# A change to a kernel

A Trainium2 kernel in Tile. Each change is traced through the code before it is run; then its result is given, and at the end why.

## The inputs

From the reference program:

~~~python
D_MODEL = 1024
BATCH = 1
SEQ = 256
DEPTH = 1
POOL_WINDOWS = (2, 4, 8, 16)
POOL_GROUPS = len(POOL_WINDOWS)
POOL_WIDTH = D_MODEL // 2
POOL_GROUP_DIM = POOL_WIDTH // POOL_GROUPS
ATTN_HEADS = 8
HEAD_DIM = 64
ATTN_WIDTH = ATTN_HEADS * HEAD_DIM
MOBA_BLOCK = 256
MOBA_TOPK = 3
MOBA_Q_CHUNK = 64
ROPE_THETA = 500000.0
ROT_DIM = HEAD_DIM // 4
N_BRANCHES = 2
IN_PROJ_WIDTH = POOL_WIDTH + 3 * ATTN_WIDTH + N_BRANCHES * D_MODEL
PEER_HEADS = 8
PEER_NKEYS = 128
PEER_EXPERTS = PEER_NKEYS * PEER_NKEYS
PEER_QDIM = 256
PEER_HALF = PEER_QDIM // 2
PEER_TOPK = 16
PEER_TOKEN_CHUNK = 128
EPS = 1e-6
NEG = -1e30
CHUNK = 64
N_HEADS_A = 8
N_HEADS_B = 8
D_A = N_HEADS_A * HEAD_DIM
D_B = N_HEADS_B * HEAD_DIM
D_MIX = D_A + D_B
N_LEFT_CHUNKS = 8
BAND_CHUNKS = N_LEFT_CHUNKS + 1
REL_CLIP = 128
Q_BLOCK = 128
D_FF = 2816
CONV_WIDTH = 3
LN_EPS = 1e-5
DEEPNORM_ALPHA = (2.0 * DEPTH) ** 0.25
DEEPNORM_BETA = (8.0 * DEPTH) ** -0.25
PROJ_COLS = 3 * D_A + N_HEADS_A + 3 * D_B
def setup_inputs(seed=0):
    out = dict(first_inputs(seed))
    for name, value in second_inputs(seed + 1).items():
        if name != "x":
            out[name + "_2"] = value
    return out
def setup_inputs(seed=0):
    import zlib
    import numpy as np
    out = dict(_drawn_inputs(seed))
    spreads = {}
    factors = {'b_ada': 4.549,
     'norm_mix_g': 8.0,
     'pool_scale': 3.049,
     'norm_ffn_g': 18.483,
     'norm_final_g': 2.731,
     'b_forget_2': 37.784,
     'rel_bias_2': 3.541,
     'ln1_b_2': 2.828,
     'conv_b_2': 6.493,
     'ln2_b_2': 2.839}
    for name, (base, spread) in spreads.items():
        noise = np.random.default_rng([zlib.crc32(name.encode()), seed]).standard_normal(out[name].shape)
        drawn = base * np.exp(spread * noise) if base else spread * noise
        out[name] = __import__('jax').numpy.asarray(drawn.astype(out[name].dtype))
    for name, factor in factors.items():
        out[name] = (out[name] * factor).astype(out[name].dtype)
    return out
~~~

## The kernel

This version passes the check below. Parts that the changes do not touch are left out, as marked.

~~~python
from contextlib import ExitStack
import concourse.bass as bass
import concourse.tile as tile
from concourse import mybir
from concourse._compat import with_exitstack
F32 = mybir.dt.float32
F32R = mybir.dt.float32r
I32 = mybir.dt.int32
U32 = mybir.dt.uint32
AF = mybir.ActivationFunctionType
OP = mybir.AluOpType
AX = mybir.AxisListType
T, D = 256, 1024
KC = D // 128
NKEY = 128
NH, K = 8, 16
BIG = 1e30
EPS = 1e-6
LN_EPS = 1e-5
ALPHA = 2.0 ** 0.25
D_FF = 2816
FC = D_FF // 128
class Weights:
    def __init__(self, nc, pool, blocks, raw_ahead, split_ahead):
        self.nc, self.pool, self.blocks = nc, pool, blocks
        self.raw_ahead, self.split_ahead = raw_ahead, split_ahead
        self.raw, self.parts, self.ring, self.n_raw, self.n_split = {}, {}, set(), 0, 0
        self.limit, self.queue = len(blocks), nc.sync
    def _tile(self, i, tag, dt, bufs):
        a, b = self.blocks[i][1]
        t = self.pool.tile([128, 1056], dt, tag=tag, name=tag, bufs=bufs)
        return t[:, :a * b].rearrange("p (a b) -> p a b", a=a)
    def _split(self, i):
        raw = self.raw[i]
        if not self.blocks[i][2]:
            self.parts[i] = raw
            return
        hi = self._tile(i, "hi", F32R, self.split_ahead)
        lo = self._tile(i, "lo", F32R, self.split_ahead)
        self.nc.scalar.copy(hi, raw)
        self.nc.vector.tensor_tensor(lo, raw, hi.bitcast(F32), op=OP.subtract)
        self.parts[i] = (hi, lo)
        self.ring.discard(i)
    def place(self, i, t):
        a, b = self.blocks[i][1]
        self.raw[i] = t[:, :a * b].rearrange("p (a b) -> p a b", a=a)
        self.queue.dma_start(self.raw[i], self.blocks[i][0])
    def prefetch(self, upto=None):
        upto = min(len(self.blocks) if upto is None else upto, self.limit)
        while self.n_raw < upto and (self.n_raw in self.raw or len(self.ring) < self.raw_ahead):
            i = self.n_raw
            if i not in self.raw:
                self.raw[i] = self._tile(i, "raw", F32, self.raw_ahead)
                self.queue.dma_start(self.raw[i], self.blocks[i][0])
                self.ring.add(i)
            self.n_raw += 1
    def ensure(self, first, upto):
        self.ring = {i for i in self.ring if i >= first}
        self.prefetch()
        while self.n_split < min(upto, self.n_raw):
            self._split(self.n_split)
            self.n_split += 1
            self.prefetch()
    def get(self, i, ahead=None):
        self.ensure(i, i + (ahead or self.split_ahead))
        return self.parts.pop(i)
class Steps:
    def __init__(self, *gens):
        self.gens = list(gens)
    def run(self, n=1):
        for _ in range(n):
            while self.gens:
                try:
                    next(self.gens[0])
                    break
                except StopIteration:
                    self.gens.pop(0)
    def drain(self):
        while self.gens:
            self.run()
@with_exitstack
def fused_blocks_kernel(ctx: ExitStack, tc: tile.TileContext, a, out: bass.AP):
    nc = tc.nc
    ctx.enter_context(tc.manual_schedule())
    const = ctx.enter_context(tc.tile_pool(name="const", bufs=1))
    big = ctx.enter_context(tc.tile_pool(name="big", bufs=1))
    wpool = ctx.enter_context(tc.tile_pool(name="wpool", bufs=1))
    ps = ctx.enter_context(tc.tile_pool(name="ps", bufs=1, space=bass.MemoryType.PSUM))
    def slot(tag, name, dt=F32):
        return big.tile([128, 2048], dt, tag=tag, name=name)
    def slot3(tag, name, a_, dt=F32):
        return slot(tag, name, dt).rearrange("p (a b) -> p a b", a=a_)
    def mm_tile(name="mm"):
        return ps.tile([128, 512], F32, tag="mm", name=name, bufs=2)
    def aux_tile(name="aux"):
        return ps.tile([128, 512], F32, tag="aux", name=name, bufs=2)
    def mm3(o, lh, ll, rh, rl, first, last):
        nc.tensor.matmul(o, lh, rh, start=first, stop=False)
        nc.tensor.matmul(o, lh, rl, start=False, stop=False)
        nc.tensor.matmul(o, ll, rh, start=False, stop=last)
    def split(hi, lo, src):
        nc.scalar.copy(hi, src)
        nc.vector.tensor_tensor(lo, src, hi.bitcast(F32), op=OP.subtract)
    blocks, W = [], {}
    def block(src, shape, do_split=True):
        blocks.append((src, shape, do_split))
        return len(blocks) - 1
    def cols(key, w, c0, n):
        src = w[:, c0:c0 + n].rearrange("(k p) f -> p k f", p=128)
        W[key] = [block(src[:, k:k + 4], (4, n)) for k in range(0, w.shape[0] // 128, 4)]
    def add_dot(n):
        W["dot", n] = block(a["w_ada_t"][n * 128:(n + 1) * 128].rearrange("p (o f) -> p o f", o=1), (1, 1024), False)
    def add_ada(g, kc, half):
        c0 = g * 2048 + half * 1024
        W["ada", g, kc, half] = block(a["w_ada"][0][kc * 128:(kc + 1) * 128, c0:c0 + 1024]
                                      .rearrange("p (o f) -> p o f", o=2), (2, 512), False)
    def in_block(j, g):
        src = a["w_in"][0][g * 512:(g + 1) * 512, j * 256:(j + 1) * 256].rearrange("(k p) f -> p k f", p=128)
        W.setdefault(("in", j), []).append(block(src, (4, 256)))
    FIRST = (2, 3, 4, 5)
    for g in range(2):
        for kc in range(4 * g, 4 * g + 4):
# ... lines 123 to 131 left out
    for j in range(4):
        for key, name in (("bp", "w_branch_pool"), ("ba", "w_branch_attn")):
            cols((key, j), a[name][0], j * 256, 256)
            add_ada(*later.pop(0))
    for j in range(4):
        cols(("out", j), a["w_out"][0], j * 256, 256)
    for j in range(8):
        cols(("wq", j), a["peer_wq"][0], j * 256, 256)
    in2_order = [1544, 2056, 2568, 1800, 2312, 2824, 256, 768, 1280, 0, 512, 1024]
    for c0 in in2_order:
        cols(("in2", c0), a["w_in_2"][0], c0, 264 if c0 == 1280 else 256)
    w_out2 = a["w_out_2"][0].rearrange("(k p) f -> p k f", p=128)
    for g in (1, 0):
        for j in range(4):
            W["out2", g, j] = block(w_out2[:, 4 * g:4 * g + 4, j * 256:(j + 1) * 256], (4, 256))
    w_up, w_down = a["w_up_2"][0], a["w_down_2"][0]
    for j in range(FC // 2 + 1):
        if j < FC // 2:
            cols(("up", j, 0), w_up, j * 256, 256)
            cols(("up", j, 1), w_up, D_FF + j * 256, 256)
        if j > 0:
            for kc in (2 * j - 2, 2 * j - 1):
                W["down", kc] = block(w_down[kc * 128:(kc + 1) * 128].rearrange("p (o f) -> p o f", o=1), (1, 1024))
    ws = Weights(nc, wpool, blocks, 7, 4)
    side, ada_side = [Steps()], [Steps()]
    def ends(outs, i, kc, n):
        return kc == 0 and i == 0, kc == n - 1 and i == len(outs) - 1
    def token_major(key, acts, outs, steps=(1, 1), shared=True):
        n = len(W[key]) * 4
        for g, i in enumerate(W[key]):
            w = ws.get(i)
            for t, o in enumerate(outs):
                ts = slice(t * 128, (t + 1) * 128)
                for k in range(4):
                    kc = 4 * g + k
                    h, l = acts(kc)
                    mm3(o, h[:, ts], l[:, ts], w[0][:, k, :], w[1][:, k, :], *(ends(outs, t, kc, n) if shared else (kc == 0, kc == n - 1)))
            ada_side[0].run()
            side[0].run(steps[g])
    def feature_major(key, acts, outs, steps=(1, 1)):
        n = len(W[key]) * 4
        for g, i in enumerate(W[key]):
            w = ws.get(i)
            for f, o in enumerate(outs):
                fs = slice(f * 128, (f + 1) * 128)
                for k in range(4):
                    kc = 4 * g + k
                    h, l = acts(kc)
                    mm3(o, w[0][:, k, fs], w[1][:, k, fs], h, l, *ends(outs, f, kc, n))
            ada_side[0].run()
            side[0].run(steps[g])
    def parts(hi, lo):
        return lambda kc: (hi[:, kc, :], lo[:, kc, :])
    def halves(o):
        return [o[:, 0:256], o[:, 256:512]]
    def pair3(o):
        return o.rearrange("p (c t) -> p c t", c=2)
    c_col = const.tile([128, 2, KC], F32, name="c_col")
    nc.sync.dma_start(c_col[:, 0], a["c_t"])
    ada_buf = slot3("A", "ada_buf", 2)
    c_all, ada_out = ada_buf[:, 0], ada_buf[:, 1]
    nc.sync.dma_start(c_all, a["c"].to_broadcast([128, D]))
    xT = slot3("B", "xT", KC)
    nc.sync.dma_start(xT, a["x_t"])
    vcol = const.tile([128, 76], F32, name="vcol")
    nc.sync.dma_start(vcol, a["cols1"])
    ws.prefetch(6)
    ident = const.tile([128, 128], F32, name="ident")
    nc.scalar.dma_start(ident, a["ident"])
    es = ExitStack()
    tmp = es.enter_context(tc.tile_pool(name="tmp1", bufs=2))
    pp = es.enter_context(tc.tile_pool(name="pp1", bufs=1, space=bass.MemoryType.PSUM))
    ones = const.tile([128, 128], F32, name="ones")
    nc.vector.memset(ones, 1.0)
    eps_t = const.tile([128, 2], F32, name="eps_t")
# ... lines 207 to 211 left out
    G_MIX, P_SCALE, G_FFN, G_FIN = 48, 56, 60, 68
    modc = const.tile([128, 48], F32, name="modc")
    def square_sums(o, sq, dcs):
        for dc in dcs:
            for t in range(2):
                nc.tensor.matmul(o[:, t:t + 1], sq[:, dc, t * 128:(t + 1) * 128], ones[:, 0:1],
                                 start=dc == 0 and t == 0, stop=dc == KC - 1 and t == 1)
    def rstd_rows(o, rstd):
        nc.scalar.activation(rstd, o[:, 0:2], AF.Sqrt, bias=eps_t[:, 0:1], scale=1.0 / D)
        nc.vector.reciprocal(rstd, rstd)
        rows = o[:, 128:384]
        for t in range(2):
            nc.tensor.matmul(rows[:, t * 128:(t + 1) * 128], rstd[:, t:t + 1].to_broadcast([128, 128]), ident,
                             start=t == 0, stop=t == 1)
        return rows
    def softmax(tmp, neg):
        mn = tmp.tile([128, 2], F32, tag="mn", name="mn")
        sm = tmp.tile([128, 2], F32, tag="sm", name="sm")
        p = tmp.tile([128, 384], F32, tag="p", name="p", bufs=3)
# ... lines 231 to 240 left out
    def attention(pp, tmp, qT, kT, v, logits, y_hi, y_lo, heads=range(8)):
        p, pts, yp = {}, {}, {}
        for i in range(8 + 3):
            if 0 <= i - 2 < 8:
                h = heads[i - 2]
                pt = pp.tile([128, 384], F32, tag="s", name="pt", bufs=2)
                for n in range(3):
                    nc.tensor.transpose(pt[:, n * 128:(n + 1) * 128], p[h][:, n * 128:(n + 1) * 128], ident)
                pts[h] = tmp.tile([128, 384], F32, tag="pts", name="pts")
                nc.scalar.copy(pts[h], pt)
            if 0 <= i - 3 < 8:
                h = heads[i - 3]
                c, b = h // 2, 64 * (h % 2)
                if b == 0:
                    yp[c] = pp.tile([128, 256], F32, tag="y", name="yp", bufs=1)
# ... lines 256 to 262 left out
            if i < 8:
                h = heads[i]
                c, b = h // 2, 64 * (h % 2)
                sc = pp.tile([128, 384], F32, tag="s", name="sc", bufs=2)
# ... lines 267 to 272 left out
                neg = tmp.tile([128, 384], F32, tag="neg", name="neg")
# ... lines 274 to 277 left out
    rstd = const.tile([128, 2], F32, name="rstd")
    nc.scalar.activation(sq, xT, AF.Square)
    xn = slot3("F", "xn", KC)
    def mod_dot(n):
        w = ws.get(W["dot", n], 1)
        nc.vector.scalar_tensor_tensor(ada_out, w[:, 0], 1.0, c_all, op0=OP.mult, op1=OP.mult, accum_out=modc[:, n:n + 1])
    mod_row = {}
    def modulation():
        for g in (1, 2):
            mp = pp.tile([128, 512], F32, tag="o", name="mp")
            for kc in range(KC):
                for half in range(2):
# ... lines 290 to 294 left out
                    if (kc, half) == (KC - 1, 1):
                        mod_row[g] = tmp.tile([128, 512], F32, tag="modrow", name="modrow", bufs=1)
# ... lines 297 to 300 left out
    def mod_columns(g):
        mt = aux_tile("mt")
        for b in range(4):
            nc.tensor.transpose(mt[:, b * 128:(b + 1) * 128], mod_row[g][:, b * 128:(b + 1) * 128], ident)
        v = mt.rearrange("p (b j r) -> p j b r", b=4, j=4)[:, :, :, 0]
        s = slice(16 * g, 16 * g + 16)
        nc.vector.tensor_tensor(modc[:, s].rearrange("p (j b) -> p j b", j=4), v,
                                vcol[:, s].rearrange("p (j b) -> p j b", j=4), op=OP.add)
    A1 = const.tile([128, KC], F32, name="A1")
    def subtract(lo, full, hi):
        nc.vector.tensor_tensor(lo, full, hi.bitcast(F32), op=OP.subtract)
    def affine_split(his, los, fulls, srcs, scales, biases, between=None):
        last = None
        for hi, lo, f, src, scale, bias in zip(his, los, fulls, srcs, scales, biases):
            nc.scalar.activation(hi, src, AF.Identity, bias=bias, scale=scale)
            nc.vector.tensor_scalar(f, src, scale, bias, op0=OP.mult, op1=OP.add)
            if last:
                subtract(*last)
            last = (lo, f, hi)
            if between:
                next(between, None)
        subtract(*last)
    def blocks_of(t):
        return [t[:, kc, :] for kc in range(KC)]
    def columns(t, c0=0):
        return [t[:, c0 + kc:c0 + kc + 1] for kc in range(KC)]
    hh, hl = slot3("C", "hh", KC, F32R), slot3("D", "hl", KC, F32R)
    full = (tmp.tile([128, 256], F32, tag="mtmp", name="mtmp", bufs=3) for _ in range(KC))
# ... lines 329 to 333 left out
    qk_ps = [mm_tile(), mm_tile()] + [pp.tile([128, 512], F32, tag=tag, name="qk_ps") for tag in ("o", "y")]
    raws = {}
    def rope(j):
        rp = aux_tile("rp")
        nc.tensor.matmul(rp, rot, raws[j], start=True, stop=True)
        t = tmp.tile([128, 2, 256], F32, tag="rtmp", name="rtmp")
        nc.vector.tensor_tensor(t, pair3(rp), cs[:, 1:2, :].to_broadcast([128, 2, 256]), op=OP.mult)
        dst = qk[:, 2 * (j - 2):2 * (j - 2) + 2, :]
        nc.vector.tensor_tensor(dst, pair3(raws[j]), cs[:, 0:1, :].to_broadcast([128, 2, 256]), op=OP.mult)
        nc.vector.tensor_tensor(dst, dst, t, op=OP.add)
    for g in range(2):
        ks = slice(4 * g, 4 * g + 4)
        for kc in range(4 * g, 4 * g + 4):
# ... lines 347 to 360 left out
        if g == 0:
            rot = tmp.tile([128, 128], F32, name="rot", bufs=1)
            nc.scalar.dma_start(rot, a["rot"])
            cs = tmp.tile([128, 2, 256], F32, name="cs", bufs=1)
            nc.scalar.dma_start(cs, a["rope"])
        for j, o in zip(FIRST, qk_ps):
# ... lines 367 to 372 left out
            if g == 1:
                if j > FIRST[0]:
                    rope(j - 1)
                raws[j] = tmp.tile([128, 512], F32, tag="qraw", name="qraw")
                nc.scalar.activation(raws[j], o, AF.Copy, scale=-0.125 if j < 4 else 1.0)
    rope(FIRST[-1])
    cmask = const.tile([128, 384], F32, name="cmask")
# ... lines 380 to 382 left out
    pw = tmp.tile([128, 4, 128], F32, name="pw", bufs=1)
# ... lines 384 to 387 left out
    c_rep = const.tile([128, KC, 32], F32, name="c_rep")
    nc.vector.tensor_copy(c_rep, c_col[:, 0, :, None].to_broadcast([128, KC, 32]))
    ada_side[0] = Steps(modulation())
    def token_block(j, dst):
        o = mm_tile()
        token_major(("in", j), h_parts, halves(o))
        c0 = (j % 2) * 256
        nc.scalar.copy(dst[:, :, c0:c0 + 256], pair3(o))
    token_block(6, vtok)
    token_block(7, vtok)
    class CausalLogits:
        add = None
        @staticmethod
        def finish(h, neg, sc):
            nc.vector.tensor_tensor(neg, sc, cmask, op=OP.add)
    def two_parts(tag, name):
        t = slot3(tag, name, 8, F32R)
        return t[:, 0:4, :], t[:, 4:8, :]
    yh, yl = two_parts("I", "y_moba")
    poh, pol = two_parts("J", "y_pool")
    def pool_steps():
        df = {}
        for i in range(5):
            if i > 0:
                g = i - 1
                o = aux_tile("pl2")
                nc.tensor.matmul(o[:, :256], pw[:, g, :], df[g], start=True, stop=True)
                m = tmp.tile([128, 256], F32, tag="pm", name="pm")
                nc.scalar.activation(m, o[:, :256], AF.Copy, scale=vcol[:, P_SCALE + g:P_SCALE + g + 1])
                split(poh[:, g, :], pol[:, g, :], m)
            if i < 4:
                gs = slice(i * 128, (i + 1) * 128)
                o = aux_tile("pl")
                nc.tensor.matmul(o[:, 0:256], utok[:, 0, gs], band[:, i, 0:256], start=True, stop=False)
                nc.tensor.matmul(o[:, 128:256], utok[:, 1, gs], band[:, i, 256:384], start=False, stop=True)
                df[i] = tmp.tile([128, 256], F32, tag="df", name="df")
                nc.scalar.copy(df[i], o[:, :256])
            yield
    side[0] = Steps(attention(pp, tmp, qT, kT, vtok, CausalLogits, yh, yl), pool_steps())
    token_block(0, utok)
    token_block(1, utok)
    gate = [slot3("E", "gate_p", KC), slot3("F", "gate_a", KC)]
    for j in range(8, 16):
        o = mm_tile()
        feature_major(("in", j), h_parts, halves(o))
        fc, b = (2 * (j - 8)) % 8, (j - 8) // 4
        if j == 11:
            nc.scalar.activation(gate[0][:, 0:6], gate[0][:, 0:6], AF.Sigmoid)
        nc.scalar.activation(gate[b][:, fc:fc + 2, :], pair3(o), AF.Copy if j < 11 else AF.Sigmoid)
    side[0].drain()
    warm = const.tile([128, 1], F32, name="warm")
    nc.scalar.activation(warm, eps_t[:, 0:1], AF.Sqrt)
    mh, ml = slot3("C", "mh", KC, F32R), slot3("D", "ml", KC, F32R)
    for j in range(4):
        m = []
        for n, (key, y) in enumerate((("bp", parts(poh, pol)), ("ba", parts(yh, yl)))):
            o = mm_tile()
            feature_major((key, j), y, halves(o))
            t = tmp.tile([128, 2, 256], F32, tag=f"m{n}", name=f"m{n}")
            nc.vector.tensor_tensor(t, pair3(o), gate[n][:, 2 * j:2 * j + 2], op=OP.mult)
            m.append(t)
        nc.vector.tensor_tensor(m[0], m[0], m[1], op=OP.add)
        split(mh[:, 2 * j:2 * j + 2, :], ml[:, 2 * j:2 * j + 2, :], m[0])
    mod_columns(2)
    A2 = const.tile([128, KC], F32, name="A2")
    nc.vector.scalar_tensor_tensor(A2, modc[:, 32:40], 1.0, vcol[:, G_FFN:G_FFN + 8], op0=OP.add, op1=OP.mult)
    sq2 = slot3("E", "sq2", KC)
    xa = slot3("A", "xa", KC)
    sq_ps = pp.tile([128, 512], F32, tag="y", name="sq_ps2")
    for j in range(4):
        o = mm_tile()
        feature_major(("out", j), parts(mh, ml), halves(o))
        if j:
            square_sums(sq_ps, sq2, (2 * j - 2, 2 * j - 1))
        for f in range(2):
            dc = 2 * j + f
            nc.vector.scalar_tensor_tensor(xT[:, dc, :], o[:, f * 256:(f + 1) * 256], modc[:, 16 + dc:17 + dc],
                                           xT[:, dc, :], op0=OP.mult, op1=OP.add)
            nc.scalar.activation(sq2[:, dc, :], xT[:, dc, :], AF.Square)
            nc.scalar.activation(xa[:, dc, :], xT[:, dc, :], AF.Copy, scale=A2[:, dc:dc + 1])
    square_sums(sq_ps, sq2, (6, 7))
    rs = rstd_rows(sq_ps, rstd)
    h2h, h2l = slot3("C", "h2h", KC, F32R), slot3("D", "h2l", KC, F32R)
    h2T = slot3("F", "h2T", KC)
    rs_sb = tmp.tile([128, 256], F32, name="rs_sb", bufs=1)
    nc.scalar.copy(rs_sb, rs)
    shift2 = columns(modc, 24)
    def h2_rest(kc):
        nc.vector.scalar_tensor_tensor(h2l[:, kc, :], xa[:, kc, :], shift2[kc], h2h[:, kc, :].bitcast(F32),
                                       op0=OP.add, op1=OP.subtract)
    for kc in (2, 4, 6):
        nc.gpsimd.tensor_tensor(xa[:, kc, :], xa[:, kc, :], rs_sb, op=OP.mult)
    for kc in range(KC):
        if kc not in (2, 4, 6):
            nc.vector.tensor_tensor(xa[:, kc, :], xa[:, kc, :], rs, op=OP.mult)
        nc.scalar.activation(h2h[:, kc, :], xa[:, kc, :], AF.Identity, bias=shift2[kc])
        if kc:
            h2_rest(kc - 1)
    h2_rest(KC - 1)
    for kc in range(KC):
        nc.scalar.activation(h2T[:, kc, :], xa[:, kc, :], AF.Identity, bias=shift2[kc])
    es.close()
    es = ExitStack()
    pp = es.enter_context(tc.tile_pool(name="pp2", bufs=1, space=bass.MemoryType.PSUM))
    kp = es.enter_context(tc.tile_pool(name="kp", bufs=2))
    iota16 = const.tile([128, 16], F32, name="iota16")
    nc.gpsimd.iota(iota16, pattern=[[1, 16]], base=0, channel_multiplier=0, allow_small_or_imprecise_dtypes=True)
    scores, experts, gsm = {}, {}, {}
    def queries(h):
        o = mm_tile()
        for g, i in enumerate(W["wq", h]):
            w = ws.get(i)
            for f in range(2):
                fs = slice(f * 128, (f + 1) * 128)
                for k in range(4):
                    kc = 4 * g + k
                    mm3(o[:, f * 256:(f + 1) * 256], w[0][:, k, fs], w[1][:, k, fs], h2h[:, kc, :], h2l[:, kc, :],
                        kc == 0 and f == 0, kc == KC - 1 and f == 1)
            if g == 0:
                yield
        qv = kp.tile([128, 512], F32, tag="qv", name="qv")
        nc.scalar.copy(qv, o)
        yield
        sp = aux_tile("sp")
        for t in range(2):
            for f in range(2):
                nc.tensor.matmul(sp[:, (2 * t + f) * 128:(2 * t + f + 1) * 128],
                                 qv[:, f * 256 + t * 128:f * 256 + t * 128 + 128], keyT[:, 2 * h + f, :],
                                 start=True, stop=True)
        scores[h] = kp.tile([128, 4, 128], F32, tag="scores", name="scores", bufs=8)
        nc.scalar.copy(scores[h], sp.rearrange("p (a b) -> p a b", a=4))
        yield
    def top16(vals, idx, src, scratch):
        nc.vector.max(vals[:, 0:8], src)
        nc.vector.max_index(idx[:, 0:8], vals[:, 0:8], src)
        yield
        nc.vector.match_replace(scratch, vals[:, 0:8], src, -3e38)
        nc.vector.max(vals[:, 8:16], scratch)
        nc.vector.max_index(idx[:, 8:16], vals[:, 8:16], scratch)
        yield
    def topk(t, h):
        s = scores[h][:, 2 * t:2 * t + 2]
        sv = kp.tile([128, 2, K], F32, tag="sv", name="sv")
        si = kp.tile([128, 2, K], U32, tag="si", name="si")
        cv = kp.tile([128, K], F32, tag="cv", name="cv")
        ci = kp.tile([128, K], U32, tag="ci", name="ci")
        scr = kp.tile([128, 256], F32, tag="scr", name="scr", bufs=1)
        for i in range(2):
            yield from top16(sv[:, i], si[:, i], s[:, i], scr[:, :128])
        cand = kp.tile([128, K, K], F32, tag="cand", name="cand", bufs=1)
        nc.vector.tensor_tensor(cand, sv[:, 0, :, None].to_broadcast([128, K, K]),
                                sv[:, 1, None, :].to_broadcast([128, K, K]), op=OP.add)
        flat = cand.rearrange("p a b -> p (a b)")
        sif = kp.tile([128, 2, K], F32, tag="sif", name="sif")
        nc.vector.tensor_copy(sif, si)
        rc = kp.tile([128, 2, K], U32, tag="rc", name="rc")
        rcf = kp.tile([128, 2, K], F32, tag="rcf", name="rcf")
        sel = kp.tile([128, 2, K], F32, tag="sel", name="sel")
        ex = kp.tile([128, K], I32, tag="ex", name="ex", bufs=3)
        experts[t, h] = ex
        def select(k0, n):
            ks = slice(k0, k0 + n)
            nc.vector.tensor_single_scalar(rc[:, 0, ks], ci[:, ks], 4, op=OP.logical_shift_right)
            nc.vector.tensor_single_scalar(rc[:, 1, ks], ci[:, ks], 15, op=OP.bitwise_and)
            nc.vector.tensor_copy(rcf[:, :, ks], rc[:, :, ks])
            yield
            for f in range(2):
                eq = kp.tile([128, K, K], F32, tag="eq", name="eq", bufs=1)
                e = eq[:, 0:n]
                nc.vector.tensor_tensor(e, rcf[:, f, ks, None].to_broadcast([128, n, K]),
                                        iota16[:, None, :].to_broadcast([128, n, K]), op=OP.is_equal)
                nc.vector.tensor_tensor(e, e, sif[:, f, None, :].to_broadcast([128, n, K]), op=OP.mult)
                nc.vector.tensor_reduce(sel[:, f, ks], e, axis=AX.X, op=OP.add)
                yield
            nc.vector.scalar_tensor_tensor(ex[:, ks], sel[:, 0, ks], float(NKEY), sel[:, 1, ks], op0=OP.mult, op1=OP.add)
        best = top16(cv, ci, flat, scr)
        if (t, h) == (0, 0):
            next(best)
            yield from select(0, 8)
            yield
            yield from best
            yield from select(8, 8)
        else:
            yield from best
            yield from select(0, 16)
        ng = kp.tile([128, 1], F32, tag="ng", name="ng")
        nc.vector.tensor_single_scalar(ng, cv[:, 0:1], -1.0, op=OP.mult)
        g = kp.tile([128, K], F32, tag="g", name="g", bufs=3)
        sm = kp.tile([128, 1], F32, tag="gs", name="gs")
        nc.scalar.activation(g, cv, AF.Exp, bias=ng, accum_out=sm)
        nc.vector.reciprocal(sm, sm)
        nc.vector.tensor_scalar(g, g, sm, None, op0=OP.mult)
        gsm[t, h] = g
        yield
    def token_rows(o, src, t, c0, n):
        for i in range(n):
            nc.tensor.transpose(o[:, i * 128:(i + 1) * 128], src[:, c0 + i, t * 128:(t + 1) * 128], ident)
    tags = {"u": ["E", "H", "I"], "v": ["J", "G", "A"]}
    tables = {"u": a["peer_u"][0], "v": a["peer_v"][0]}
    counts, rows = {"u": 0, "v": 0}, {}
    def gather(kind, unit, k):
        if k % 2 == 0:
            rows[kind] = slot3(tags[kind][counts[kind] % 3], kind + "rows", 2)
            counts[kind] += 1
        g = rows[kind][:, k % 2, :]
        nc.gpsimd.indirect_dma_start(out=g, out_offset=None, in_=tables[kind],
                                     in_offset=bass.IndirectOffsetOnAxis(ap=experts[unit][:, k:k + 1], axis=0))
        return g
    gates = slot3("K", "gates", 2)
    gate2, gfin = gates[:, 0], gates[:, 1]
    st = const.tile([128, 4], F32, name="st")
    def finish_tile(t, acc):
        y = slot3("F", "y_peer", 2)
        for n in range(2):
            s = slice(n * 512, (n + 1) * 512)
            x1 = aux_tile()
            token_rows(x1, xT, t, 4 * n, 4)
            nc.vector.tensor_tensor(y[:, 0, s], acc[:, s], gate2[:, s], op=OP.mult)
            nc.vector.tensor_tensor(y[:, 1, s], y[:, 0, s], x1, op=OP.add)
            nc.scalar.activation(y[:, 0, s], y[:, 1, s], AF.Square, accum_out=st[:, n:n + 1])
        nc.vector.tensor_tensor(st[:, 2:3], st[:, 0:1], st[:, 1:2], op=OP.add)
        nc.scalar.activation(st[:, 3:4], st[:, 2:3], AF.Sqrt, bias=eps_t[:, 0:1], scale=1.0 / D)
        nc.vector.reciprocal(st[:, 3:4], st[:, 3:4])
        for n in range(2):
            s = slice(n * 512, (n + 1) * 512)
            nc.vector.scalar_tensor_tensor(xin[:, t, s], y[:, 1, s], st[:, 3:4], gfin[:, s], op0=OP.mult, op1=OP.mult)
            o = aux_tile()
            for i in range(4):
                nc.tensor.transpose(o[:, i * 128:(i + 1) * 128], xin[:, t, (4 * n + i) * 128:(4 * n + i + 1) * 128], ident)
            o4 = o.rearrange("p (a b) -> p a b", a=4)
            hi, lo = (p[:, 4 * n:4 * n + 4, t * 128:(t + 1) * 128] for p in (xh, xl))
            split(hi, lo, o4)
    Steps(queries(0)).drain()
    h2rows = pp.tile([128, 1024], F32, tag="h2", name="h2rows")
    token_rows(h2rows, h2T, 0, 0, KC)
    next_topk = Steps(topk(0, 0), topk(0, 1))
    next_topk.run(8)
    dot = kp.tile([128, 1024], F32, tag="dot", name="dot", bufs=1)
    more_queries = Steps(queries(1))
    units = [(t, h) for t in range(2) for h in range(NH)]
    HK = K // 2
    runs = [(unit, half) for unit in units for half in range(2)]
    wgts = {}
    act = None
    for n, run in enumerate(runs + [None]):
        prev = runs[n - 1] if n else None
        if run:
            unit, half = run
            after = units[n // 2 + 1] if n // 2 + 1 < len(units) else None
            if half == 0:
                act = kp.tile([128, K], F32, tag="act", name="act")
                if after and n:
                    next_topk = Steps(topk(*after))
                if n // 2 + 2 < NH:
                    more_queries.gens.append(queries(n // 2 + 2))
            if run == ((1, 0), 0):
                h2rows = pp.tile([128, 1024], F32, tag="h2", name="h2rows")
                token_rows(h2rows, h2T, 1, 0, KC)
        if n == 12:
            xin = slot3("L", "xin", 2)
            nc.sync.dma_start(gfin, a["norm_final_g"][None, :].to_broadcast([128, D]))
            for c in range(0, KC, 4):
                o = aux_tile()
                for i in range(4):
                    nc.tensor.transpose(o[:, i * 128:(i + 1) * 128],
                                        modc[:, 40 + c + i:41 + c + i].to_broadcast([128, 128]), ident)
                nc.scalar.copy(gate2[:, c * 128:(c + 4) * 128], o)
        if prev and prev[0][1] == 0 and prev[1] == 0:
            acc = pp.tile([128, 1024], F32, tag="acc", name="acc")
        for k in range(HK):
            if run:
                u = gather("u", unit, half * HK + k)
            if prev:
                v = gather("v", prev[0], prev[1] * HK + k)
            if run:
                nc.vector.scalar_tensor_tensor(dot, u, 1.0, h2rows, op0=OP.mult, op1=OP.mult,
                                               accum_out=act[:, half * HK + k:half * HK + k + 1])
            if n == 0 and k < 3:
                more_queries.run()
            elif k in (3, 6):
                more_queries.run()
            next_topk.run(2 if n == 1 else 1)
            if prev:
                dg = kp.tile([128, 128], F32, tag="dg", name="dg", bufs=3)
                nc.scalar.activation(dg, ident, AF.Copy, scale=wgts[prev][:, k:k + 1])
                for c in range(2):
                    s = slice(c * 512, (c + 1) * 512)
                    nc.tensor.matmul(acc[:, s], dg, v[:, s], start=prev == ((prev[0][0], 0), 0) and k == 0,
                                     stop=prev == ((prev[0][0], NH - 1), 1) and k == HK - 1)
        if run:
            if half == 1:
                next_topk.drain()
            w = kp.tile([128, HK], F32, tag="wgt", name="wgt")
            ks = slice(half * HK, (half + 1) * HK)
            nc.scalar.activation(w, act[:, ks], AF.Gelu)
            nc.vector.tensor_tensor(w, w, gsm[unit][:, ks], op=OP.mult)
            wgts[run] = w
        if n == len(runs) - 1:
            nc.scalar.activation(warm, eps_t[:, 0:1], AF.Sqrt)
        if prev and prev[0][1] == NH - 1 and prev[1] == 1:
            if prev[0][0] == 0:
                xh, xl = slot3("C", "xh", KC, F32R), slot3("D", "xl", KC, F32R)
            finish_tile(prev[0][0], acc)
    es.close()
    es = ExitStack()
    pp = es.enter_context(tc.tile_pool(name="pp3", bufs=1, space=bass.MemoryType.PSUM))
    fp = es.enter_context(tc.tile_pool(name="fp", bufs=2))
    def to_features(src, hi, lo, scale, bias):
        tiles = [mm_tile(), aux_tile(), mm_tile(), aux_tile()]
        for kc in range(KC):
            for t in range(2):
                nc.tensor.transpose(tiles[kc // 2][:, (kc % 2) * 256 + t * 128:(kc % 2) * 256 + (t + 1) * 128],
                                    src[:, t, kc * 128:(kc + 1) * 128], ident)
        full = (fp.tile([128, 256], F32, tag="feat", name="feat", bufs=3) for _ in range(KC))
        affine_split(blocks_of(hi), blocks_of(lo), full, [o for t in tiles for o in halves(t)], columns(scale),
                     columns(bias))
    biases = [slot(tag, "bias")[:, :1536].rearrange("p (h s) -> p h s", h=4) for tag in "AF"]
    for i in range(2):
        nc.sync.dma_start(biases[i], a["bias"][:, 4 * i:4 * i + 4])
    tri = fp.tile([128, 128], F32, name="tri", bufs=1)
    nc.sync.dma_start(tri, a["tri"])
    bfg = fp.tile([128, 8], F32, name="bfg", bufs=1)
    nc.sync.dma_start(bfg, a["b_forget_2"].to_broadcast([128, 8]))
    col2 = const.tile([128, 192], F32, name="col2")
    nc.sync.dma_start(col2, a["cols2"])
    ccol = col2[:, 0:176].rearrange("p (a b) -> p a b", a=4)
    g_ln, b_ln = col2[:, 176:184], col2[:, 184:192]
    qka = slot3("E", "qka", 8)
    qkb = slot3("G", "qkb", 8)
    vab = slot3("H", "vab", 4)
    va, vb = vab[:, 0:2], vab[:, 2:4]
    yah, yal = two_parts("I", "y_fox")
    ybh, ybl = two_parts("J", "y_band")
    ftok = fp.tile([128, 2, 8], F32, name="ftok", bufs=1)
    lf = fp.tile([128, 2, 8], F32, name="lf", bufs=1)
    ncum = fp.tile([128, 2, 8], F32, name="ncum", bufs=1)
    x_parts = parts(xh, xl)
    def features2(c0, dst, scale, steps=(0, 0)):
        o = mm_tile()
        feature_major(("in2", c0), x_parts, halves(o), steps)
        nc.scalar.activation(dst, pair3(o), AF.Copy, scale=scale)
    def tokens2(c0, dst, steps=(0, 0)):
        o = mm_tile()
        token_major(("in2", c0), x_parts, halves(o), steps)
        nc.scalar.copy(dst, pair3(o))
    class FoxLogits:
        @staticmethod
        def add(h, o, i):
            l0 = lf[:, 0, h:h + 1].to_broadcast([128, 128])
            if i == 0:
                nc.tensor.matmul(o, l0, tri, start=False, stop=True)
            else:
                l1 = lf[:, 1, h:h + 1].to_broadcast([128, 128])
                nc.tensor.matmul(o[:, 0:128], l0, tri, start=False, stop=False)
                nc.tensor.matmul(o[:, 128:256], l0, ones, start=False, stop=False)
                nc.tensor.matmul(o[:, 128:256], l1, tri, start=False, stop=True)
        @staticmethod
        def finish(h, neg, sc):
            for i, s in enumerate((slice(0, 128), slice(128, 384))):
                nc.vector.scalar_tensor_tensor(neg[:, s], sc[:, s], ncum[:, i, h:h + 1], cmask[:, s],
                                               op0=OP.add, op1=OP.add)
# ... lines 749 to 751 left out
        def finish(h, neg, sc):
            nc.vector.tensor_tensor(neg, sc, biases[h // 4][:, h % 4], op=OP.subtract)
            nc.vector.memset(neg[0:64, 64:128], BIG)
            nc.vector.memset(neg[0:64, 320:384], BIG)
# ... lines 756 to 769 left out
    sp_ = fp.tile([128, 2, 8], F32, name="sp_", bufs=1)
    nc.vector.scalar_tensor_tensor(sp_, ftok, -1.0, ftok, op0=OP.mult, op1=OP.max)
    nc.scalar.activation(sp_, sp_, AF.Exp, scale=-1.0)
    nc.scalar.activation(sp_, sp_, AF.Ln, bias=1.0)
# ... lines 774 to 777 left out
    def cum_steps():
        o = aux_tile()
        nc.tensor.matmul(o[:, 0:8], tri, lf[:, 0], start=True, stop=True)
        nc.tensor.matmul(o[:, 8:16], ones, lf[:, 0], start=True, stop=False)
        nc.tensor.matmul(o[:, 8:16], tri, lf[:, 1], start=False, stop=True)
        nc.scalar.activation(ncum, o[:, 0:16].rearrange("p (t h) -> p t h", t=2), AF.Copy, scale=-1.0)
        yield
# ... lines 785 to 790 left out
    def out2(g, j, y, order=(0, 1, 2, 3)):
        w = ws.get(W["out2", g, j])
        for t in range(2):
            ts = slice(t * 128, (t + 1) * 128)
            for k in order:
                h, l = y(k)
                mm3(mixed[j][:, t * 256:(t + 1) * 256], h[:, ts], l[:, ts], w[0][:, k, :], w[1][:, k, :],
                    g == 1 and k == order[0] and t == 0, g == 0 and k == order[-1] and t == 1)
# ... lines 799 to 806 left out
    def row_stats(fp, bs):
        mv = fp.tile([128, 4], F32, tag="mv", name="mv")
        nc.vector.bn_aggr(mv[:, 0:2], bs.rearrange("p a b -> p (a b)"))
        nc.scalar.activation(mv[:, 2:3], mv[:, 1:2], AF.Sqrt, bias=eps_t[:, 1:2])
        nc.vector.reciprocal(mv[:, 2:3], mv[:, 2:3])
        nc.vector.scalar_tensor_tensor(mv[:, 3:4], mv[:, 0:1], -1.0, mv[:, 2:3], op0=OP.mult, op1=OP.mult)
        return mv
    def gain_bias(x, gb):
        nc.vector.tensor_tensor(x, x, gb[:, 0], op=OP.mult)
        nc.vector.tensor_tensor(x, x, gb[:, 1], op=OP.add)
    r1 = slot3("E", "r1", 2)
    bs = fp.tile([128, 2, 4, 6], F32, name="bs", bufs=1)
# ... lines 819 to 836 left out
    pp = es.enter_context(tc.tile_pool(name="pp4", bufs=1, space=bass.MemoryType.PSUM))
    fp = es.enter_context(tc.tile_pool(name="fp4", bufs=2))
    down = [pp.tile([128, 1024], F32, tag=f"down{t}", name=f"down{t}") for t in range(2)]
    def conv(o, c, tag):
        u = fp.tile([128, 2, 256], F32, tag=tag, name=tag)
        for f in range(2):
            src, dst = o[:, f * 256:(f + 1) * 256], u[:, f, :]
            nc.scalar.activation(dst, src, AF.Identity, bias=ccol[:, 3, c + f:c + f + 1],
                                 scale=ccol[:, 2, c + f:c + f + 1])
            for n in (1, 2):
                nc.vector.scalar_tensor_tensor(dst[:, n:], src[:, :256 - n], ccol[:, 2 - n, c + f:c + f + 1],
                                               dst[:, n:], op0=OP.mult, op1=OP.add)
        return u
    x2_parts = parts(xh2, xl2)
    y = {}
    def down_proj(kc, w, tiles=(0, 1)):
        yh_, yl_ = y[kc // 2]
        for t in tiles:
            ts = slice((kc % 2) * 256 + t * 128, (kc % 2) * 256 + (t + 1) * 128)
            for n in range(2):
                ns = slice(n * 512, (n + 1) * 512)
                mm3(down[t][:, ns], yh_[:, ts], yl_[:, ts], w[0][:, 0, ns], w[1][:, 0, ns], kc == 0, kc == FC - 1)
    for j in range(FC // 2 + 1):
        us = []
        if j < FC // 2:
            for part in range(2):
                o = mm_tile()
                feature_major(("up", j, part), x2_parts, halves(o))
                us.append(conv(o, part * FC + 2 * j, f"u{part}"))
        if j > 0:
            if j < FC // 2:
                for kc in (2 * j - 2, 2 * j - 1):
                    down_proj(kc, ws.get(W["down", kc]))
            else:
                w = [ws.get(W["down", kc]) for kc in (2 * j - 2, 2 * j - 1)]
                for t in range(2):
                    for i in range(2):
                        down_proj(2 * j - 2 + i, w[i], (t,))
        if j < FC // 2:
            nc.scalar.activation(us[1], us[1], AF.Gelu_apprx_tanh)
            nc.vector.tensor_tensor(us[0], us[0], us[1], op=OP.mult)
            y[j] = [fp.tile([128, 512], F32R, tag=n, name=n) for n in ("yh", "yl")]
            split(*y[j], us[0].rearrange("p a b -> p (a b)"))
    o_ap = out[0].rearrange("(t p) d -> p t d", p=128)
    r2 = slot3("E", "r2", 2)
    bs = fp.tile([128, 2, 2, 6], F32, name="bs", bufs=1)
    nc.scalar.activation(warm, eps_t[:, 0:1], AF.Sqrt)
    for t in range(2):
# ... lines 885 to 888 left out
        mv = row_stats(fp, bs[:, t])
        for n in range(2):
            s = slice(n * 512, (n + 1) * 512)
            nc.vector.scalar_tensor_tensor(r2[:, t, s], r2[:, t, s], mv[:, 0:1], lnp[1][:, 0, s],
                                           op0=OP.subtract, op1=OP.mult)
            nc.vector.scalar_tensor_tensor(r2[:, t, s], r2[:, t, s], mv[:, 2:3], lnp[1][:, 1, s],
                                           op0=OP.mult, op1=OP.add)
            nc.sync.dma_start(o_ap[:, t, s], r2[:, t, s])
    es.close()
_NAMES = ["c", "w_ada", "w_in", "pool_w", "w_branch_pool", "w_branch_attn", "w_out", "peer_wq", "peer_u", "peer_v", "norm_final_g", "w_in_2", "b_forget_2", "w_out_2", "ln1_g_2", "ln1_b_2", "w_up_2",
          "w_down_2", "ln2_g_2", "ln2_b_2"]
def _constants(np):
    c = {"ident": np.eye(128, dtype=np.float32)}
    rot = np.zeros((128, 128), np.float32)
    for b in (0, 64):
        for i in range(8):
            rot[b + 8 + i, b + i] = -1.0
            rot[b + i, b + 8 + i] = 1.0
    c["rot"] = rot
    half = 8
    inv = np.float32(500000.0) ** (-np.arange(half, dtype=np.float32) / np.float32(half))
    ang = np.arange(T, dtype=np.float32)[:, None] * inv[None, :].astype(np.float32)
    rope = np.zeros((128, 2, T), np.float32)
    rope[:, 0] = 1.0
    for b in (0, 64):
        for i in range(16):
            rope[b + i, 0] = np.cos(ang[:, i % 8])
            rope[b + i, 1] = np.sin(ang[:, i % 8])
    c["rope"] = rope
    q, k = np.arange(128)[:, None], np.arange(128)[None, :]
    m = np.where(k <= q, 0.0, BIG).astype(np.float32)
    c["cmask"] = np.concatenate([m, np.zeros((128, 128), np.float32), m], axis=1)
    c["tri"] = (q <= k).astype(np.float32)
    band = np.zeros((128, 4, 384), np.float32)
    for g, w in enumerate((2, 4, 8, 16)):
        full = np.zeros((T, T), np.float32)
        for t in range(T):
            lo = max(t + 1 - w, 0)
            full[lo:t + 1, t] = np.float32(1.0) / np.float32(min(t + 1, w))
            full[t, t] -= np.float32(1.0)
        band[:, g, 0:256] = full[0:128]
        band[:, g, 256:384] = full[128:256, 128:256]
    c["band"] = band
    return c
def kernel(**inputs):
    import numpy as np
# ... lines 935 to 937 left out
    from concourse.bass_utils import run_bass_kernel_spmd as _run
    arrays = {n: np.ascontiguousarray(inputs[n]) for n in _NAMES}
    arrays["cols1"] = np.ascontiguousarray(np.concatenate([np.ravel(inputs[n]) for n in (
        "b_ada", "norm_mix_g", "pool_scale", "norm_ffn_g", "norm_final_g")]).reshape(76, 128).T)
    arrays["cols2"] = np.ascontiguousarray(np.concatenate([np.ravel(inputs[n]) for n in (
        "conv_w_2", "conv_b_2", "ln1_g_2", "ln1_b_2")]).reshape(192, 128).T)
    arrays["x_t"] = np.ascontiguousarray(np.asarray(inputs["x"])[0].T.reshape(KC, 128, T).transpose(1, 0, 2))
    arrays["c_t"] = np.ascontiguousarray(np.ravel(inputs["c"]).reshape(KC, 128).T)
# ... lines 946 to 954 left out
    aps = {n: nc.dram_tensor(f"in_{n}_dram", v.shape, _mybir.dt.from_np(v.dtype), kind="ExternalInput").ap()
           for n, v in arrays.items()}
    o = nc.dram_tensor("out_0_dram", (1, T, D), _mybir.dt.from_np(np.dtype("float32")), kind="ExternalOutput").ap()
# ... lines 958 to 962 left out
~~~

## The check

Each version is built for the chip and then run in the instruction-level simulator with its race detector on. The run must end, and the outputs must be finite and agree with the reference within bounds. A version can fail by a data race, a semaphore race, a deadlock, NaN or inf, wrong values, a read of memory that it has not written, or a refusal by the build. The simulator fills memory that was never written with NaN and refuses most reads of bytes that still belong to an earlier tile. Tile gives a tile its slot at its first write; tiles of one tag take their slots in the order in which the code first writes them, while other ready work may be reordered; a deadlock over slots is found when the kernel is built. The race detector takes semaphore waits and drains, with what follows from them, as order. Queue order serves between TensorE's matmuls and transposes, except in the row-tile case below; on another engine it does not order a compute instruction's write after an earlier compute instruction's read, whatever the distance. It also counts as data races, when nothing orders them, two engines on one PSUM bank and 32-partition quadrant, reads included; two matmuls from different row tiles of one tiling mode into one bank and quadrant; and two Pool instructions in which different Q7 cores both read or both write the same 16 partitions, the cores being counted from each operand's start partition. A wait on an engine's compute instruction covers its earlier compute instructions. Most reads of SBUF or PSUM bytes last written under another tensor's name are refused, padding included.

## Change 1, to the kernel above

~~~diff
--- before.py
+++ after.py
@@ -90,8 +90,11 @@
         return big.tile([128, 2048], dt, tag=tag, name=name)
     def slot3(tag, name, a_, dt=F32):
         return slot(tag, name, dt).rearrange("p (a b) -> p a b", a=a_)
-    def mm_tile(name="mm"):
-        return ps.tile([128, 512], F32, tag="mm", name=name, bufs=2)
+    mm_all = ps.tile([128, 1024], F32, name="mm_all")
+    mm_count = [0]
+    def mm_tile():
+        mm_count[0] += 1
+        return mm_all[:, 512 * (mm_count[0] % 2):512 * (mm_count[0] % 2) + 512]
     def aux_tile(name="aux"):
         return ps.tile([128, 512], F32, tag="aux", name=name, bufs=2)
     def mm3(o, lh, ll, rh, rl, first, last):
@@ -153,6 +156,11 @@
             for kc in (2 * j - 2, 2 * j - 1):
                 W["down", kc] = block(w_down[kc * 128:(kc + 1) * 128].rearrange("p (o f) -> p o f", o=1), (1, 1024))
     ws = Weights(nc, wpool, blocks, 7, 4)
+    wq_blocks = [i for j in range(8) for i in W["wq", j]]
+    def place(tag, first):
+        t = slot3(tag, "wq" + tag, 2)
+        for n in range(2):
+            ws.place(wq_blocks[first + n], t[:, n])
     side, ada_side = [Steps()], [Steps()]
     def ends(outs, i, kc, n):
         return kc == 0 and i == 0, kc == n - 1 and i == len(outs) - 1
@@ -437,6 +445,8 @@
     side[0].drain()
     warm = const.tile([128, 1], F32, name="warm")
     nc.scalar.activation(warm, eps_t[:, 0:1], AF.Sqrt)
+    place("G", 2)
+    place("K", 11)
     mh, ml = slot3("C", "mh", KC, F32R), slot3("D", "ml", KC, F32R)
     for j in range(4):
         m = []
@@ -451,6 +461,7 @@
     mod_columns(2)
     A2 = const.tile([128, KC], F32, name="A2")
     nc.vector.scalar_tensor_tensor(A2, modc[:, 32:40], 1.0, vcol[:, G_FFN:G_FFN + 8], op0=OP.add, op1=OP.mult)
+    place("J", 4)
     sq2 = slot3("E", "sq2", KC)
     xa = slot3("A", "xa", KC)
     sq_ps = pp.tile([128, 512], F32, tag="y", name="sq_ps2")
@@ -484,8 +495,6 @@
         if kc:
             h2_rest(kc - 1)
     h2_rest(KC - 1)
-    for kc in range(KC):
-        nc.scalar.activation(h2T[:, kc, :], xa[:, kc, :], AF.Identity, bias=shift2[kc])
     es.close()
     es = ExitStack()
     pp = es.enter_context(tc.tile_pool(name="pp2", bufs=1, space=bass.MemoryType.PSUM))
@@ -496,7 +505,7 @@
     def queries(h):
         o = mm_tile()
         for g, i in enumerate(W["wq", h]):
-            w = ws.get(i)
+            w = ws.get(i, 2 if h == 0 else None)
             for f in range(2):
                 fs = slice(f * 128, (f + 1) * 128)
                 for k in range(4):
@@ -582,7 +591,7 @@
     def token_rows(o, src, t, c0, n):
         for i in range(n):
             nc.tensor.transpose(o[:, i * 128:(i + 1) * 128], src[:, c0 + i, t * 128:(t + 1) * 128], ident)
-    tags = {"u": ["E", "H", "I"], "v": ["J", "G", "A"]}
+    tags = {"u": ["E", "H", "I"], "v": ["A", "G", "J"]}
     tables = {"u": a["peer_u"][0], "v": a["peer_v"][0]}
     counts, rows = {"u": 0, "v": 0}, {}
     def gather(kind, unit, k):
@@ -593,8 +602,6 @@
         nc.gpsimd.indirect_dma_start(out=g, out_offset=None, in_=tables[kind],
                                      in_offset=bass.IndirectOffsetOnAxis(ap=experts[unit][:, k:k + 1], axis=0))
         return g
-    gates = slot3("K", "gates", 2)
-    gate2, gfin = gates[:, 0], gates[:, 1]
     st = const.tile([128, 4], F32, name="st")
     def finish_tile(t, acc):
         y = slot3("F", "y_peer", 2)
@@ -611,19 +618,24 @@
         for n in range(2):
             s = slice(n * 512, (n + 1) * 512)
             nc.vector.scalar_tensor_tensor(xin[:, t, s], y[:, 1, s], st[:, 3:4], gfin[:, s], op0=OP.mult, op1=OP.mult)
+        for n in range(2):
             o = aux_tile()
             for i in range(4):
                 nc.tensor.transpose(o[:, i * 128:(i + 1) * 128], xin[:, t, (4 * n + i) * 128:(4 * n + i + 1) * 128], ident)
             o4 = o.rearrange("p (a b) -> p a b", a=4)
             hi, lo = (p[:, 4 * n:4 * n + 4, t * 128:(t + 1) * 128] for p in (xh, xl))
             split(hi, lo, o4)
+    first_in2 = W["in2", in2_order[0]][0]
+    ws.limit = first_in2 + 2
     Steps(queries(0)).drain()
+    for kc in range(KC):
+        nc.scalar.activation(h2T[:, kc, :], xa[:, kc, :], AF.Identity, bias=shift2[kc])
     h2rows = pp.tile([128, 1024], F32, tag="h2", name="h2rows")
     token_rows(h2rows, h2T, 0, 0, KC)
     next_topk = Steps(topk(0, 0), topk(0, 1))
     next_topk.run(8)
     dot = kp.tile([128, 1024], F32, tag="dot", name="dot", bufs=1)
-    more_queries = Steps(queries(1))
+    more_queries = Steps(*(queries(h) for h in range(1, NH)))
     units = [(t, h) for t in range(2) for h in range(NH)]
     HK = K // 2
     runs = [(unit, half) for unit in units for half in range(2)]
@@ -638,20 +650,21 @@
                 act = kp.tile([128, K], F32, tag="act", name="act")
                 if after and n:
                     next_topk = Steps(topk(*after))
-                if n // 2 + 2 < NH:
-                    more_queries.gens.append(queries(n // 2 + 2))
+            if n == 14:
+                token_rows(mm_all, h2T, 1, 0, KC)
             if run == ((1, 0), 0):
-                h2rows = pp.tile([128, 1024], F32, tag="h2", name="h2rows")
-                token_rows(h2rows, h2T, 1, 0, KC)
+                h2rows = mm_all
         if n == 12:
             xin = slot3("L", "xin", 2)
-            nc.sync.dma_start(gfin, a["norm_final_g"][None, :].to_broadcast([128, D]))
-            for c in range(0, KC, 4):
-                o = aux_tile()
-                for i in range(4):
-                    nc.tensor.transpose(o[:, i * 128:(i + 1) * 128],
-                                        modc[:, 40 + c + i:41 + c + i].to_broadcast([128, 128]), ident)
-                nc.scalar.copy(gate2[:, c * 128:(c + 4) * 128], o)
+            gates = slot3("K", "gates", 2)
+            gate2, gfin = gates[:, 0], gates[:, 1]
+            for dst, src in ((gate2, modc[:, 40:48]), (gfin, vcol[:, G_FIN:G_FIN + 8])):
+                for c in range(0, KC, 4):
+                    o = aux_tile()
+                    for i in range(4):
+                        nc.tensor.transpose(o[:, i * 128:(i + 1) * 128],
+                                            src[:, c + i:c + i + 1].to_broadcast([128, 128]), ident)
+                    nc.scalar.copy(dst[:, c * 128:(c + 4) * 128], o)
         if prev and prev[0][1] == 0 and prev[1] == 0:
             acc = pp.tile([128, 1024], F32, tag="acc", name="acc")
         for k in range(HK):
@@ -662,9 +675,7 @@
             if run:
                 nc.vector.scalar_tensor_tensor(dot, u, 1.0, h2rows, op0=OP.mult, op1=OP.mult,
                                                accum_out=act[:, half * HK + k:half * HK + k + 1])
-            if n == 0 and k < 3:
-                more_queries.run()
-            elif k in (3, 6):
+            if n == 0 and k in (0, 1, 2, 4, 6) or 0 < n < 4 and k % 2 or n >= 4 and k in (3, 6):
                 more_queries.run()
             next_topk.run(2 if n == 1 else 1)
             if prev:
@@ -674,6 +685,10 @@
                     s = slice(c * 512, (c + 1) * 512)
                     nc.tensor.matmul(acc[:, s], dg, v[:, s], start=prev == ((prev[0][0], 0), 0) and k == 0,
                                      stop=prev == ((prev[0][0], NH - 1), 1) and k == HK - 1)
+        if not run:
+            ws.limit, ws.queue = len(blocks), nc.gpsimd
+            ws.prefetch()
+            ws.queue = nc.sync
         if run:
             if half == 1:
                 next_topk.drain()
@@ -895,7 +910,7 @@
                                            op0=OP.mult, op1=OP.add)
             nc.sync.dma_start(o_ap[:, t, s], r2[:, t, s])
     es.close()
-_NAMES = ["c", "w_ada", "w_in", "pool_w", "w_branch_pool", "w_branch_attn", "w_out", "peer_wq", "peer_u", "peer_v", "norm_final_g", "w_in_2", "b_forget_2", "w_out_2", "ln1_g_2", "ln1_b_2", "w_up_2",
+_NAMES = ["c", "w_ada", "w_in", "pool_w", "w_branch_pool", "w_branch_attn", "w_out", "peer_wq", "peer_u", "peer_v", "w_in_2", "b_forget_2", "w_out_2", "ln1_g_2", "ln1_b_2", "w_up_2",
           "w_down_2", "ln2_g_2", "ln2_b_2"]
 def _constants(np):
     c = {"ident": np.eye(128, dtype=np.float32)}
~~~

### Trace

1. Hunks in order.
- `mm_tile` hands out alternating halves of one PSUM tile `mm_all` [128,1024], in place of tag "mm" with two slots.
- `place` is added, using `Weights.place`, for `wq` blocks in borrowed SBUF tags.
- `place("G", 2)` and `place("K", 11)` come after the side drain, `place("J", 4)` after the branch loop.
- `h2T` (tag F) is written after `queries(0)`.
- `get(i, 2)` is used for h == 0.
- The v tags become A, G, J.
- `gates` (K) moves to n == 12.
- `finish_tile` transposes in a second loop.
- `ws.limit` is lowered, then restored with the gpsimd queue at n == 32.
- Queries 1..7 are queued at once with a new run pattern.
- The second token tile's rows go to `mm_all` at n == 14.
- `gfin` comes from `vcol`, and `norm_final_g` leaves `_NAMES`.

2. `mm_all`: 1024 fp32 is 4096 B, two 2 KiB banks, what two "mm" slots took. `pp2` has `h2` (2 banks) and `acc` (2), `ps` has `mm_all` (2) and aux (2): 8 banks. Each view is 512 wide and starts at 0 or 512, so no matmul output crosses a bank.

3. Can a view be reused while its older user still has reads to come? Count 1 gives columns 512..1023, count 2 gives 0..511, count 3 the first again. With two slots, a third tile's first write already needed one of the two tiles before it to be released, or the build would have found a cycle. Printed users hold at most two: `qk_ps` takes two, `to_features` two with two aux. `queries` keeps `o` across a yield, but nothing else in that loop calls `mm_tile`. Accesses to the shared tensor are still tracked, and any same-bank pair on two engines is serialized. The left-out `mixed` lines cannot be counted here.

4. Has `n_raw` already passed a block when `place` names it? Let p be the ada block after the last "in" block. The branch blocks and the ada blocks between them are p+1..p+16, "out" p+17..p+24, `wq` p+25..p+40, in2 from p+41.
- At `place("G", 2)`, splits reach p+3 and the raw ring holds at most 7, so `n_raw` is at most p+11. G's blocks are p+27 and p+28, K's p+36 and p+37: not reached.
- At `place("J", 4)`, the last gets are around p+15 or p+16. With splits through p+19 and seven ring entries, `n_raw` is at most p+27; the placed p+27 and p+28 are stepped over to p+29 at most. Block `wq` 4 is p+29 and is not in `raw`, so with the ring full the loop stops before it.

The suspicion closes, narrowly.

5. Ring accounting. `place` adds nothing to `ring`, and the loop steps over placed blocks with `self.n_raw in self.raw`. At get(p+24) the splits reach p+27, and the ring takes 31..35, 38, 39: seven raw slots, `n_raw` = p+40. The later limit is p+41+2 = p+43, above that. Each placed view is 1024 wide, equal to 4*256, and matches its source [128,4,256]; DMA fp32 to fp32 on sync is legal.

6. Do the borrowed slots have readers left?
- J's earlier tile is `y_pool`, last read by the "bp" product at j = 3, earlier in code than `place("J", 4)`.
- G and K get their new tiles after `side[0].drain()`, so attention and pooling have been issued. Who held them is partly in left-out lines. Printed code after that reads no older G or K tile.
- The sync DMAs wait only for work whose weights were queued earlier, so no cycle appears.

7. v gathers against `wq` splits: is a placed block still to be split when v takes the slot? get(p+24) splits through `wq` 2. `get(i, 2)` in query 0 adds none. At n = 0, k = 0, `queries(1)` calls get(`wq` 2) with 4 ahead, which splits 3, 4 and 5. The first v gathers come at n = 1: A at k = 0, G at k = 2, J at k = 4. Both placed tiles have all their reads issued one n before. Parts outstanding are `wq` 2..5, four, the depth of tags hi and lo.

8. K: blocks 11 and 12. Block 12 is split at get(`wq` 9) in query 4. Each query takes three runs; n = 0 gives 5, n = 1..3 give 4 each (17), n = 4 gives 19, n = 5 gives 21 = 7*3. Query 4 ends by run 12, in n = 2. `gates` first writes K at n = 12, long after.

9. Are `scores[h]` written before `topk` reads them? topk(0,0) has 13 steps: 8 run before the loop, 5 at n = 0, k = 0..4. topk(0,1) begins at k = 5; query 1's third run is at k = 2. topk(0,2) begins at n = 2 with 9 runs done, so queries 1..3 are finished. topk(0,3) begins at n = 4 with 17 done. topk(0,7) begins at n = 12, all done. `gsm[0,0]` is set at k = 4, before the weight product at the end of n = 0. `scores` has 8 slots for 8 heads.

10. `h2T` and `xa`. Nothing writes tag F between the tile call and the moved activations, and `token_rows` follows them. `xa` (A) is read there, before v takes A at n = 1. `rs_sb`, closed with `tmp1`, is not read again.

11. `mm_all` as `h2rows`. At n = 14 eight transposes fill both banks; the last query's `nc.scalar.copy(qv, o)` was at n = 5 and is tracked. Vector reads of the old `h2rows` go on in `pp2` banks. The swap happens at n == 16, and the reads end at n = 31, before `to_features` or in2 writes `mm_all`. The product has one PSUM input, legal for VectorE by the Trainium skill's PSUM page. `y_peer` takes F at the end of n = 16, after `h2T`'s last read at n = 14.

12. `gfin`. `cols1` reshaped (76,128) and transposed gives `vcol[p, c]` = element c*128+p; G_FIN = 68 plus 8 is 76, in range, with `norm_final_g` last. Transposing a broadcast column yields that value along the row, the layout the product wants. `gates` is read only from n = 16 on. The removed DMA was the only printed use of `a["norm_final_g"]`; `cols1` still reads `inputs`.

13. Limit and queue. get(`wq` 15) asks for splits to p+44, cut by `n_raw` = p+43: two in2 blocks split, two of four slots. At n = 32 prefetch issues seven raw loads on gpsimd, behind finished gathers; their raw slots' splits are already issued. Plain fp32 loads are allowed there. `queue` returns to sync.

14. `finish_tile`: both `xin` halves are written before the transposes that read them, and `xh`/`xl` slices are unchanged.

15. No fault is found in the printed lines. The riskiest new access is the v gather into J and G over placed weights, closed by the splits issued from `queries(1)` at n = 0, k = 0. The remaining doubt is the holders of G and K and the `mixed` views in left-out lines. The forecast is a pass.

Verdict before the run: it passes the check (chance of passing: 86 in 100).

### Result

The version passed the check.

## Why change 1 passed

A near version deadlocked:

~~~text
DeadlockException: Deadlock detected!
Tile vrows_2643 (needed by I-2646, InstDMACopy from kernel.py::602) is waiting for a slot of tag 'J' of pool 'big' (bufs=1); all of that tag's slots are held by wqJ_1935.
If the tiles on a line above must be live at the same time, raise bufs= for their tag or give some of them another tag.
  line 973, in kernel: with _tile.TileContext(nc) as tc:
~~~

From that version to this one:

~~~diff
--- before.py
+++ after.py
@@ -446,5 +446,5 @@
     warm = const.tile([128, 1], F32, name="warm")
     nc.scalar.activation(warm, eps_t[:, 0:1], AF.Sqrt)
-    place("G", 7)
+    place("G", 2)
     place("K", 11)
     mh, ml = slot3("C", "mh", KC, F32R), slot3("D", "ml", KC, F32R)
@@ -462,5 +462,5 @@
     A2 = const.tile([128, KC], F32, name="A2")
     nc.vector.scalar_tensor_tensor(A2, modc[:, 32:40], 1.0, vcol[:, G_FFN:G_FFN + 8], op0=OP.add, op1=OP.mult)
-    place("J", 9)
+    place("J", 4)
     sq2 = slot3("E", "sq2", KC)
     xa = slot3("A", "xa", KC)
@@ -592,5 +592,5 @@
         for i in range(n):
             nc.tensor.transpose(o[:, i * 128:(i + 1) * 128], src[:, c0 + i, t * 128:(t + 1) * 128], ident)
-    tags = {"u": ["E", "H", "I"], "v": ["A", "J", "G"]}
+    tags = {"u": ["E", "H", "I"], "v": ["A", "G", "J"]}
     tables = {"u": a["peer_u"][0], "v": a["peer_v"][0]}
     counts, rows = {"u": 0, "v": 0}, {}
~~~

The riskiest place is the loan of slots J and G, each with one buffer, to `wq` blocks. A v gather can take such a slot only once both placed blocks have been split, since `_split` holds their last reads.

With `place("G", 2)` and `place("J", 4)`, the blocks are `wq` 2 to 5. The first `get` of `queries(1)`, at n = 0, k = 0, asks for the splits of four blocks counted from block 2, so through block 5. The v gathers begin at n = 1: A at k = 0, G at k = 2, J at k = 4. Every read of the loans then stands earlier in the code.

In the near version J held blocks 9 and 10 and was the second v tag, taken at n = 1, k = 2. Block 10 is split only when `get` reaches block 7, in query 3's second block; by n = 1, k = 2 six query steps have run, so only queries 1 and 2 are done, with splits through block 8. The gather waited for splits that the code writes later, and they likely waited behind work needing that gather. The message names that pair of tiles, `vrows` and `wqJ`, on tag 'J'. The rule, that a slot is freed only after its tile's last access, comes from the message and Tile's slot handling.

The trace in hindsight. The forecast was right. Step 7 decided it: splits of `wq` 3, 4 and 5 at n = 0, k = 0, before G at k = 2 and J at k = 4 of n = 1. Steps 4 and 5 recount correctly, with p the ada block after the last "in" block: `n_raw` stays at or below p+29 at the J placement, and p+40 follows get(p+24). Steps 3 and 6 rested partly on left-out lines, the `mixed` views and the holders of G and K; the pass settles both for the build and simulator. A chip run is not run.

To carry over. When a one-buffer slot is lent to prefetched weights, check that the split of its last block is written before the next tile of that tag is first written, counting look-ahead and the order of the tags.
